# A change to a kernel

A Trainium2 kernel in raw Bass. Each change is traced through the code before it is run; then its result is given, and at the end why.

## The inputs

From the reference program:

~~~python
D_MODEL = 2048
BATCH = 1
SEQ = 256
DEPTH = 2
CHUNK = 64
N_A_LAYERS = DEPTH // 2
N_B_LAYERS = DEPTH - N_A_LAYERS
HG_KDIM = 128
HG_HEADS = D_MODEL // HG_KDIM
HG_VDIM = D_MODEL // HG_HEADS
HG_FDIM = HG_HEADS * HG_KDIM
HG_BLOCK = CHUNK // 4
FOX_HDIM = 128
FOX_HEADS = D_MODEL // FOX_HDIM
Q_BLOCK = 128
FORGET_BIAS_INIT = 2.0
EPS = 1e-6
DEPTH_2 = 1
RNN_WIDTH = D_MODEL
RNN_BLOCKS = 16
CONV_WIDTH = 4
RG_C = 8.0
N_HEADS = 16
HEAD_DIM = D_MODEL // N_HEADS
KV_RANK = 512
IDX_HEADS = 16
IDX_DIM = 64
TOPK_MAX = 256
PEER_HEADS = 8
PEER_KEYS = 128
PEER_EXPERTS = PEER_KEYS * PEER_KEYS
PEER_QDIM = 256
PEER_TOPK = 16
PEER_CHUNK = 128
SPLITS = (RNN_WIDTH, N_HEADS * HEAD_DIM, KV_RANK, IDX_HEADS * IDX_DIM, IDX_DIM, IDX_HEADS, D_MODEL, D_MODEL)
IN_WIDTH = sum(SPLITS)
_drawn_inputs = setup_inputs
def setup_inputs(seed=0):
    out = dict(first_inputs(seed))
    for name, value in second_inputs(seed + 1).items():
        if name != "x":
            out[name + "_2"] = value
    return out
def setup_inputs(seed=0):
    import zlib
    import numpy as np
    out = dict(_drawn_inputs(seed))
    spreads = {}
    factors = {'k_norm_w': 3.372,
     'b_q_norm_w': 3.721,
     'b_out_norm_w': 2.962,
     'rg_ba_2': 19.397,
     'rg_bx_2': 11.483,
     'kv_norm_g_2': 4.129,
     'idx_ln_g_2': 3.333,
     'idx_ln_b_2': 5.631,
     'conv_b_2': 3.027,
     'norm_ffn_g_2': 3.403}
    for name, (base, spread) in spreads.items():
        noise = np.random.default_rng([zlib.crc32(name.encode()), seed]).standard_normal(out[name].shape)
        drawn = base * np.exp(spread * noise) if base else spread * noise
        out[name] = __import__('jax').numpy.asarray(drawn.astype(out[name].dtype))
    for name, factor in factors.items():
        out[name] = (out[name] * factor).astype(out[name].dtype)
    return out
~~~

## The kernel

This version passes the check below. Parts that the changes do not touch are left out, as marked.

~~~python
from contextlib import ExitStack
import concourse.bass as bass
from concourse import mybir
ALU = mybir.AluOpType
ACT = mybir.ActivationFunctionType
AX = mybir.AxisListType
F32 = mybir.dt.float32
F32R = mybir.dt.float32r
I32 = mybir.dt.int32
U32 = mybir.dt.uint32
ds = bass.ds
P = 128
D = 2048
T = 256
KC = D // P
NT = T // P
# ... lines 17 to 19 left out
W2 = 2 * T
EPS = 1e-6
HD_SCALE = float(P) ** -0.5
# ... lines 23 to 29 left out
IDX_DIM = 64
TOPK = min(256, T // 4)
RG_C = 8.0
# ... lines 33 to 56 stand in the diff
SPLIT_AT = {"A": 0, "F": 8, "C": 24, "Q": 32}
MIX_AT = {"A": 0, "F": PAIRS, "C": 2 * PAIRS}
def past_zero(value):
    return not isinstance(value, int) or value > 0
# ... lines 61 to 67 stand in the diff
            return stack.enter_context(nc.sbuf_tensor(name, shape, dt))
        def sem(name):
            return ctx.enter_context(nc.semaphore(name))
        def sb(name, shape, dt=F32):
            return sb_in(ctx, name, shape, dt)
# ... lines 73 to 81 stand in the diff
        ones = sb("ones", [P, P])
        eps = sb("eps", [P, 1])
        lb = sb("lb", [P, KC])
        omlb = sb("omlb", [P, KC])
        rg_c = sb("rg_c", [P, KC])
        qw = sb("qw", [P, 1])
# ... lines 88 to 97 stand in the diff
        lo_ready = sem("lo_ready")
        mm_done = sem("mm_done")
        pool_passed = sem("pool_passed")
        sp_passed = sem("sp_passed")
        params_in = sem("params_in")
        bias_in = sem("bias_in")
        x_in = sem("x_in")
        consts_ready = sem("consts_ready")
        lb_e_ready = sem("lb_e_ready")
# ... lines 107 to 119 left out
        def per_stage(stage, names):
            return {n: sem(f"{stage}_{n}") for n in names.split()}
# ... lines 122 to 126 left out
        sX = per_stage("X", "ckv_read csq_ready css_done crs_ready ckv_ready kw_ready kc_ready krs_ready "
                            "kn_ready kt_done kt_ready qi_ready rel_done relu_ready relu_used")
# ... lines 129 to 139 stand in the diff
        q_a = sb_in(m, "q_a", [P, W2])
        QL = [sb_in(m, f"QL{n}", [P, W2]) for n in range(LEVELS + 1)]
        KL = [sb_in(m, f"KL{n}", [P, W2]) for n in range(LEVELS + 1)]
        TL = [sb_in(m, f"TL{n}", [P, W2 >> n]) for n in range(LEVELS)]
        lmask = sb_in(m, "lmask", [P, LEVELS, P // 2])
        AT = sb_in(m, "AT", [P, 2 * NT, P])
# ... lines 146 to 216 left out
        nmax_c = sb_in(m, "nmax_c", [P, 4])
# ... lines 218 to 263 stand in the diff
            return t[:, ds(j, n), :].rearrange("p k t -> p (k t)")
# ... lines 265 to 270 left out
        def _(eng):
            def load(i, c, src):
                if past_zero(unit(i, c, 2, 2 - 2 * RAW)):
                    eng.wait_ge(lo_ready, unit(i, c, 2, 2 - 2 * RAW))
                    eng.sem_inc(sp_passed, 1)
                eng.dma_start(raw[:, c % RAW, :], src).then_inc(w_loaded[c % RAW], 16)
            def one(w, n):
                return w[ds(n, 1)].rearrange("o p n -> p (o n)")
            def pairs(stage, sources, more=None):
                def body(i):
                    for r, (w, at) in enumerate(sources):
                        for j in range(2):
                            load(i, BASE[stage] + 2 * r + j, one(w, i * 2 + (at + j)))
                        if r == 1 and more is not None:
                            more(i)
# ... lines 286 to 303 left out
            def small(i):
# ... lines 305 to 309 left out
                for j in range(2):
                    eng.dma_start(uk[:, j], w_uk[ds(i * 2 + j, 1)].rearrange("h (c p) d -> p (h c) d", p=P)).then_inc(sC["small_in"], 16)
                    eng.dma_start(uv[:, :, j], w_uv[ds(i * 2 + j, 1)].rearrange("h (c p) d -> p (h c) d", p=P)).then_inc(sC["small_in"], 16)
                for dst, src in ((wa, rg_wa), (wx, rg_wx)):
                    eng.dma_start(dst[:, :, :], src[ds(i * 2, 2)].rearrange("n c d -> c n d")).then_inc(sC["small_in"], 16)
            pairs("C", [(w_in_c, 0), (w_in_c, HEADS), (w_in_c, 2 * HEADS), (w_in_c, 3 * HEADS)], small)
            row("OC", w_out_c, KC)
# ... lines 317 to 329 stand in the diff
            eng.memset(eps[:, :], EPS)
# ... lines 331 to 334 left out
            eng.affine_select(out=ident[:, :], in_=ident[:, :], pattern=[[-1, P]], compare_op=ALU.not_equal, fill=1.0,
                              base=0, channel_multiplier=1)
# ... lines 337 to 339 left out
            for l in range(LEVELS):
                h, nb = 1 << l, P >> (l + 1)
                v = lmask[:, l, :].rearrange("p (b r) -> p b r", r=h)
                eng.affine_select(out=v, in_=v, pattern=[[-2 * h, nb], [0, h]], compare_op=ALU.is_ge, fill=0.0,
                                  base=0, channel_multiplier=1)
            eng.drain()
            for l in range(LEVELS):
                h, nb = 1 << l, P >> (l + 1)
                v = lmask[:, l, :].rearrange("p (b r) -> p b r", r=h)
# ... lines 349 to 355 stand in the diff
                    k = slice(half * KC // 2, (half + 1) * KC // 2)
                    eng.wait_ge(hi_ready, i * (2 * RAW) + (2 * c + half + 1))
                    eng.tensor_tensor(wl[c % 2][:, k, :], raw[:, c % RAW, :].rearrange("p (k n) -> p k n", k=KC)[:, k, :],
                                      wh[c % 2][:, k, :].bitcast(F32), ALU.subtract).then_inc(lo_ready, 1)
            with eng.Fori(0, ALL_UNITS // RAW) as i:
                for c in range(RAW):
# ... lines 362 to 398 stand in the diff
                h_, l_ = wh[c % 2], wl[c % 2]
                for half in range(2):
                    eng.wait_ge(lo_ready, unit(i, c, 2, half + 1))
                    for k in range(half * KC // 2, (half + 1) * KC // 2):
                        if fresh is not None and k % 2 == 0:
                            eng.wait_ge(fresh[0], fresh[1] + k // 2 + 1)
                        eng.matmul(out, h_[:, k, :], high[:, k, :], start=(k == 0), stop=False)
                        eng.matmul(out, h_[:, k, :], low[:, k, :], start=False, stop=False)
                        last = eng.matmul(out, l_[:, k, :], high[:, k, :], start=False, stop=(k == KC - 1))
                    last.then_inc(mm_done, 1)
# ... lines 409 to 411 left out
            def product_tok(i, c, out, high, low, n=P, fresh=None):
                h_, l_ = wh[c % 2], wl[c % 2]
                for half in range(2):
                    eng.wait_ge(lo_ready, unit(i, c, 2, half + 1))
                    for k in range(half * KC // 2, (half + 1) * KC // 2):
                        if fresh is not None and k % 2 == 0:
                            eng.wait_ge(fresh[0], fresh[1] + k // 2 + 1)
                        for t in range(NT):
                            tt = slice(t * P, (t + 1) * P)
                            eng.matmul(out[t], high[:, k, tt], h_[:, k, 0:n], start=(k == 0 and t == 0), stop=False,
                                       skip_group_check=True)
                            eng.matmul(out[t], high[:, k, tt], l_[:, k, 0:n], start=False, stop=False, skip_group_check=True)
                            last = eng.matmul(out[t], low[:, k, tt], h_[:, k, 0:n], start=False, stop=(k == KC - 1),
                                              skip_group_check=True)
# ... lines 426 to 687 left out
            out_projection("OC", "C", "Q")
# ... lines 689 to 704 stand in the diff
                    eng.wait_ge(s["kt_ready"], 1)
                if past_zero(g - 1):
                    eng.wait_ge(s["sc_ready"], g - 1)
# ... lines 708 to 711 left out
                last.then_inc(s["sc_done"], 1)
            for g in range(PEER_HEADS):
                if past_zero(g - 3):
                    eng.wait_ge(s["qp_ready"], g - 3)
                for j in range(2):
                    product(0, BASE["Q"] + 2 * g + j, B[g % 4][:, j * T:(j + 1) * T], hh, hl,
                            (hl_ready, SPLIT_AT["Q"]) if g == 0 and j == 0 else None)
# ... lines 719 to 742 stand in the diff
                eng.activation(out, src, ACT.Ln, bias=eps[0:out.shape[0], 0:1], scale=scale)
                eng.drain()
                return eng.activation(out, out, ACT.Exp, scale=-0.5)
            def high_part(i, c):
                eng.wait_ge(w_loaded[c % RAW], i * (PER_PAIR // RAW * 16) + (c // RAW + 1) * 16)
                for half in range(2):
                    k = slice(half * KC // 2, (half + 1) * KC // 2)
                    if past_zero(unit(i, c, 2, half - 3)):
                        eng.wait_ge(mm_done, unit(i, c, 2, half - 3))
                    eng.activation(wh[c % 2][:, k, :], raw[:, c % RAW, :].rearrange("p (k n) -> p k n", k=KC)[:, k, :],
                                   ACT.Copy).then_inc(hi_ready, 1)
# ... lines 754 to 943 left out
            for g in range(4):
# ... lines 945 to 947 left out
                eng.activation(qi[:, g % 2, :], B[3 if g % 2 == 0 else 0][:, :], ACT.Copy,
                               scale=float(IDX_DIM) ** -0.5).then_inc(s["qi_ready"], 1)
# ... lines 950 to 953 left out
            def c_body(i, first):
# ... lines 955 to 963 left out
                eng.activation(qT_c[:, :, :].rearrange("p h t -> p (h t)"), B[1][:, :], ACT.Copy,
                               scale=HD_SCALE).then_inc(s["q_ready"], 1)
# ... lines 966 to 1000 left out
            out_stage("OC", "Q")
# ... lines 1002 to 1017 stand in the diff
                eng.activation(qp[:, g % 2, :, :].rearrange("p n t -> p (n t)"), B[g % 4][:, :], ACT.Copy).then_inc(s["qp_ready"], 1)
            def keep_scores(g):
                eng.wait_ge(s["sc_done"], g + 1)
                eng.activation(S12[:, :, g, :], B[4 + g % 2][:, :].rearrange("p (t n) -> p t n", t=NT), ACT.Copy).then_inc(s["sc_ready"], 1)
            for g in range(PEER_HEADS):
# ... lines 1023 to 1061 stand in the diff
                eng.wait_ge(rstd_ready, NORM_AT[name] + 1)
                for n, (dst, high, weight) in enumerate(outs):
# ... lines 1064 to 1090 left out
            lam = prm[:, PRM["lam"]:PRM["lam"] + KC]
# ... lines 1092 to 1129 left out
            def decays(i):
# ... lines 1131 to 1141 left out
                for l in range(LEVELS):
# ... lines 1143 to 1145 left out
                    k0_, k1_ = halves(KL[l][:, :], h), halves(KL[l + 1][:, :], h)
# ... lines 1147 to 1354 left out
            outputs_low("C", PAIRS - 1, 1)
# ... lines 1356 to 1367 stand in the diff
                    eng.max(vals[n][:, 0:8], src[n])
                eng.drain()
                for n in range(len(src)):
                    eng.max_index(inds[n][:, 0:8], vals[n][:, 0:8], src[n])
                    eng.match_replace(scratch[n], vals[n][:, 0:8], src[n], TAKEN)
                eng.drain()
                for n in range(len(src)):
                    eng.max(vals[n][:, 8:16], scratch[n])
                eng.drain()
# ... lines 1377 to 1389 stand in the diff
                    eng.tensor_copy(work[n][:, :], S12[:, tile, ds(h, 1), n * P:(n + 1) * P].rearrange("p o k -> p (o k)"))
                eng.drain()
# ... lines 1392 to 1414 stand in the diff
                eng.tensor_copy(gsum[:, 0, :], t_[:, :, 0])
                eng.drain()
                eng.tensor_tensor(t_, t_, gsum[:, 0, :].unsqueeze(2).broadcast_to(k), ALU.subtract).then_inc(s["sub_ready"], 1)
                eng.wait_ge(s["gexp_ready"], tile + 1)
                eng.tensor_reduce(gsum[:, 0, :], t_, AX.X, ALU.add)
                eng.drain()
                eng.reciprocal(gsum[:, 1, :], gsum[:, 0, :])
# ... lines 1422 to 1471 stand in the diff
    from concourse.bass_utils import run_bass_kernel_spmd
# ... lines 1473 to 1477 left out
    def wide(v):
        return np.reshape(v, (KC, P)).T
# ... lines 1480 to 1486 stand in the diff
    i_q = 2 * D + KV_RANK
    i_k = i_q + IDX_HEADS * IDX_DIM
    i_g = i_k + IDX_DIM + IDX_HEADS
    arrays = {
# ... lines 1491 to 1496 left out
        "w_latent": units(w_c[:, 2 * D:i_q]), "w_ikey": units(w_c[:, i_k:i_g]), "w_iquery": units(w_c[:, i_q:i_k]),
# ... lines 1498 to 1510 stand in the diff
~~~

## The check

Each version is built for the chip and then run in the instruction-level simulator with its race detector on. The run must end, and the outputs must be finite and agree with the reference within bounds. A version can fail by a data race, a semaphore race, a deadlock, NaN or inf, wrong values, a read of memory that it has not written, or a refusal by the build. The simulator fills memory that was never written with NaN and refuses most reads of bytes that still belong to an earlier tile. The race detector takes semaphore waits and drains, with what follows from them, as order. Queue order serves between TensorE's matmuls and transposes, except in the row-tile case below; on another engine it does not order a compute instruction's write after an earlier compute instruction's read, whatever the distance. It also counts as data races, when nothing orders them, two engines on one PSUM bank and 32-partition quadrant, reads included; two matmuls from different row tiles of one tiling mode into one bank and quadrant; and two Pool instructions in which different Q7 cores both read or both write the same 16 partitions, the cores being counted from each operand's start partition. A wait on an engine's compute instruction covers its earlier compute instructions. Most reads of SBUF or PSUM bytes last written under another tensor's name are refused, padding included.

## Change 1, to the kernel above

~~~diff
--- before.py
+++ after.py
@@ -33,24 +33,29 @@
 PEER_HEADS = 8
 PEER_TOPK = 16
 SLOTS_PER_TOKEN = PEER_HEADS * PEER_TOPK
-GB = 4
+BJ = 32
+BLOCKS = P // BJ
+TG = T // BJ
+FH = KC // 2
 PRM = {}
 for _n in ("a_norm", "a_lb", "a_onorm", "kv_norm", "b_norm", "b_onorm", "mix", "cw0", "cw1", "cw2", "cw3",
-           "cb", "ba", "bx", "lam", "ffn"):
+           "cb", "ba", "bx", "lam", "ffn", "fin"):
     PRM[_n] = len(PRM) * KC
-PRM["k_norm"] = 16 * KC
+PRM["k_norm"] = 17 * KC
 PRM["q_norm"] = PRM["k_norm"] + 1
 PRM["ckv"] = PRM["q_norm"] + 1
 PRM["idx_g"] = PRM["ckv"] + RC
 PRM["idx_b"] = PRM["idx_g"] + 1
 NPRM = PRM["idx_b"] + 1
-UNITS = {"A": 64, "OA": 16, "FG": 1, "F": 64, "OF": 16, "X": 13, "C": 64, "OC": 16, "Q": 16}
+UNITS = {"A": 64, "OA": 16, "FG": 1, "F": 64, "OF": 16, "X": 13, "C": 64, "OC": 16, "Q": 16,
+         "U0": 32, "U1": 32, "V0": 32, "U2": 32, "V1": 32, "U3": 32, "V2": 32, "V3": 32}
 BASE = {}
 _n = 0
 for _k, _v in UNITS.items():
     BASE[_k] = _n
     _n += _v
 ALL_UNITS = _n
+PEER_ORDER = [(_k[0], int(_k[1])) for _k in UNITS if _k[0] in "UV"]
 PER_PAIR = 8
 RAW = 4
 NORM_AT = {"A": 0, "F": 1, "C": 2, "Q": 3}
@@ -61,7 +66,7 @@
 def unit(i, c, per_unit, more):
     return i * (PER_PAIR * per_unit) + (c * per_unit + more)
 def program(nc, x_fm, prm_h, f_bias_h, w_in_a, w_out_a, w_fgate, w_kv, w_in_b, w_out_b, w_latent, w_ikey, w_iquery, w_in_c,
-            rg_wa, rg_wx, w_uk, w_uv, w_out_c, w_q, keys1, keys2, peer_u, peer_v, g_ffn, g_fin, out):
+            rg_wa, rg_wx, w_uk, w_uv, w_out_c, w_q, keys1, keys2, peer_u, peer_v, out):
     ctx = ExitStack()
     with ctx:
         def sb_in(stack, name, shape, dt=F32):
@@ -73,9 +78,8 @@
         xT = sb("xT", [P, KC, T])
         hh = sb("hh", [P, KC, T], F32R)
         hl = sb("hl", [P, KC, T], F32R)
-        oT = sb("oT", [P, KC, T])
         raw = sb("raw", [P, RAW, KC * P])
-        iota16 = sb("iota16", [P, PEER_TOPK])
+        iota = sb("iota", [P, P])
         prm = sb("prm", [P, NPRM])
         fbias = sb("fbias", [HEADS, 1])
         ident = sb("ident", [P, P])
@@ -88,10 +92,11 @@
         sp = sb("sp", [P, 8, KC])
         tri = sb("tri", [P, SC])
         rstd = sb("rstd", [P, T])
-        sq = sb("sq", [P, 2, W2])
-        wsets = ExitStack()
-        wh = [sb_in(wsets, f"wh{n}", [P, KC, P], F32R) for n in range(2)]
-        wl = [sb_in(wsets, f"wl{n}", [P, KC, P], F32R) for n in range(2)]
+        wh = [sb(f"wh{n}", [P, KC, P], F32R) for n in range(2)]
+        wl = [sb(f"wl{n}", [P, KC, P], F32R) for n in range(2)]
+        layers = ExitStack()
+        oT = sb_in(layers, "oT", [P, KC, T])
+        sq = sb_in(layers, "sq", [P, 2, W2])
         B = [ctx.enter_context(nc.psum_tensor(f"bank{b}", [P, 512], F32)) for b in range(8)]
         w_loaded = [sem(f"w_loaded{s}") for s in range(RAW)]
         hi_ready = sem("hi_ready")
@@ -129,11 +134,9 @@
         sC = per_stage("C", "small_in xr_read xc_ready rg_done ri_read la_ready ex_ready prod_ready root_ready q_ready "
                             "kv_done kT_ready v_ready rsig_ready asig_ready mix_ready s_done nmax_ready e_done "
                             "p_ready pt_done pt_ready o_done o_read")
-        sQ = per_stage("Q", "keys_in kt_done kt_ready xtr_done xtok_ready g_in tss_ready trs_ready htok_ready "
-                            "qp_ready sc_done sc_ready idx0_ready idx1_ready sub_ready gexp_ready z_ready "
-                            "g_ready diag_ready idx_u_copied idx_v_copied dots_done acc_done fss_ready frs_ready fin_ready stored")
-        u_loaded = [sem(f"u_loaded{b}") for b in range(GB)]
-        v_loaded = [sem(f"v_loaded{b}") for b in range(GB)]
+        sQ = per_stage("Q", "keys_in kt_done kt_ready qp_ready sc_done sc_ready sub_ready gexp_ready routed rt_done "
+                            "ghi_ready slots_ready z_read pairs_ready g_done gated ah_ready al_ready x_added "
+                            "zsq_ready zss_done zrs_ready y_ready stored")
         m = ExitStack()
         f0 = sb_in(m, "f0", [P, W2])
         k0 = sb_in(m, "k0", [P, W2])
@@ -218,46 +221,44 @@
         rsum_c = sb_in(m, "rsum_c", [P, 4])
         rinv_c = sb_in(m, "rinv_c", [P, 4])
         m.close()
-        wsets.close()
+        layers.close()
         m = ExitStack()
-        vrows = sb_in(m, "vrows", [P, GB, D])
-        x_tok = sb_in(m, "x_tok", [P, NT, D])
-        h_tok = sb_in(m, "h_tok", [P, NT, D])
-        keys = sb_in(m, "keys", [P, 2, P])
-        keysT = sb_in(m, "keysT", [P, 2, P])
-        gffn = sb_in(m, "gffn", [P, D])
-        gfin = sb_in(m, "gfin", [P, D])
-        tstat = sb_in(m, "tstat", [P, 4, NT])
-        qp = sb_in(m, "qp", [P, 2, 2, T])
-        work = [sb_in(m, f"work{n}", [P, P]) for n in range(2)]
-        rest = [sb_in(m, f"rest{n}", [P, P]) for n in range(2)]
-        vtop = sb_in(m, "vtop", [P, 2, PEER_TOPK])
-        itop = sb_in(m, "itop", [P, 2, PEER_TOPK], U32)
-        itopf = sb_in(m, "itopf", [P, 2, PEER_TOPK])
-        cand = sb_in(m, "cand", [P, PEER_TOPK * PEER_TOPK])
-        cand2 = sb_in(m, "cand2", [P, PEER_TOPK * PEER_TOPK])
-        ctop = sb_in(m, "ctop", [P, PEER_TOPK])
-        cpos = sb_in(m, "cpos", [P, PEER_TOPK], U32)
-        cab = sb_in(m, "cab", [P, 2, PEER_TOPK], U32)
-        cabf = sb_in(m, "cabf", [P, 2, PEER_TOPK])
-        onehot = sb_in(m, "onehot", [P, 2, PEER_TOPK, PEER_TOPK])
-        epart = sb_in(m, "epart", [P, 2, PEER_TOPK])
-        tops = sb_in(m, "tops", [P, NT, PEER_HEADS, PEER_TOPK])
-        gsum = sb_in(m, "gsum", [P, 2, PEER_HEADS])
-        expert = sb_in(m, "expert", [P, NT, SLOTS_PER_TOKEN], I32)
-        idx_u = sb_in(m, "idx_u", [P, GB], I32)
-        idx_v = sb_in(m, "idx_v", [P, GB], I32)
-        z4 = sb_in(m, "z4", [P, GB])
-        g4 = sb_in(m, "g4", [P, GB])
-        act4 = sb_in(m, "act4", [P, GB])
-        diag = sb_in(m, "diag", [P, GB, P])
-        fss = sb_in(m, "fss", [P, 8])
+        act = sb_in(m, "act", [P, 1, BJ, T])
+        r = ExitStack()
+        S12 = sb_in(r, "S12", [P, NT, PEER_HEADS, 2 * P])
+        keys = sb_in(r, "keys", [P, 2, P])
+        keysT = sb_in(r, "keysT", [P, 2, P])
+        qp = sb_in(r, "qp", [P, 2, 2, T])
+        work = [sb_in(r, f"work{n}", [P, P]) for n in range(2)]
+        rest = [sb_in(r, f"rest{n}", [P, P]) for n in range(2)]
+        vtop = sb_in(r, "vtop", [P, 2, PEER_TOPK])
+        itop = sb_in(r, "itop", [P, 2, PEER_TOPK], U32)
+        itopf = sb_in(r, "itopf", [P, 2, PEER_TOPK])
+        epart = sb_in(r, "epart", [P, 2, PEER_TOPK])
+        cand = sb_in(r, "cand", [P, PEER_TOPK * PEER_TOPK])
+        ctop = sb_in(r, "ctop", [P, PEER_TOPK])
+        cpos = sb_in(r, "cpos", [P, PEER_TOPK], U32)
+        cab = sb_in(r, "cab", [P, 2, PEER_TOPK], U32)
+        cabf = sb_in(r, "cabf", [P, 2, PEER_TOPK])
+        onehot = sb_in(r, "onehot", [P, 2, PEER_TOPK, PEER_TOPK])
+        cand2 = onehot[:, 0].rearrange("p a b -> p (a b)")
+        tops = sb_in(r, "tops", [P, NT, PEER_HEADS, PEER_TOPK])
+        place = sb_in(r, "place", [P, NT, 2, SLOTS_PER_TOKEN])
+        gsum = sb_in(r, "gsum", [P, 2, PEER_HEADS])
+        r.close()
+        act_odd = sb_in(m, "act_odd", [P, 1, BJ, T])
+        acts = [act, act_odd]
+        slotT = sb_in(m, "slotT", [P, 2, T])
+        g_hi = sb_in(m, "g_hi", [P, T], F32R)
+        g_lo = sb_in(m, "g_lo", [P, T])
+        hot_a = [sb_in(m, f"hot_a{n}", [P, TG, P], F32R) for n in range(2)]
+        gate_hi = [sb_in(m, f"gate_hi{n}", [P, TG, BJ], F32R) for n in range(2)]
+        gate_lo = [sb_in(m, f"gate_lo{n}", [P, TG, BJ], F32R) for n in range(2)]
+        ah = [sb_in(m, f"ah{n}", [P, 2, T], F32R) for n in range(2)]
+        al = [sb_in(m, f"al{n}", [P, 2, T], F32R) for n in range(2)]
         m.close()
-        S12 = oT[:, :, :].rearrange("p (n h) t -> p n h t", n=NT)
-        sq_scr = xT[:, 0:8, :].rearrange("p k t -> p (k t)")
-        y_tok = [xT[:, 8 * n:8 * n + 8, :].rearrange("p k t -> p (k t)") for n in range(NT)]
-        ubuf = [raw[:, b, :] for b in range(GB)]
-        vbuf = [vrows[:, b, :] for b in range(GB)]
+        y = act[:, 0].rearrange("p (h j) t -> p h j t", h=2)[:, 0]
+        zsq = act[:, 0, 2 * FH:2 * FH + 4, :].rearrange("p (n k) t -> p n (k t)", n=2)
         def col(name, j):
             return prm[:, ds(j + PRM[name], 1)] if not isinstance(j, int) else prm[:, PRM[name] + j:PRM[name] + j + 1]
         def chunk(t, j, n=1):
@@ -317,13 +318,17 @@
             eng.wait_ge(mixed, MIX_AT["C"] + PAIRS)
             for n, k_ in enumerate((keys1, keys2)):
                 eng.dma_start(keys[:, n, :], k_).then_inc(sQ["keys_in"], 16)
-            eng.dma_start(gffn[:, :], g_ffn.broadcast_to([P, D])).then_inc(sQ["g_in"], 16)
-            eng.dma_start(gfin[:, :], g_fin.broadcast_to([P, D])).then_inc(sQ["g_in"], 16)
             row("Q", w_q, KC)
-            for tile in range(NT):
-                eng.wait_ge(sQ["fin_ready"], tile + 1)
-                eng.dma_start(out[tile * P:(tile + 1) * P, :], y_tok[tile]).then_inc(sQ["stored"], 16)
-            eng.wait_ge(sQ["stored"], 16 * NT)
+            def block_of(name, table, b):
+                with eng.Fori(0, BJ // PER_PAIR) as i:
+                    for c in range(PER_PAIR):
+                        load(i, BASE[f"{name}{b}"] + c, one(table, i * PER_PAIR + (b * BJ + c)))
+            for name, b in PEER_ORDER:
+                block_of(name, peer_u if name == "U" else peer_v, b)
+            for c in range(FH):
+                eng.wait_ge(sQ["y_ready"], c + 1)
+                eng.dma_start(out[:, 2 * c:2 * c + 2, :], y[:, 2 * c:2 * c + 2, :]).then_inc(sQ["stored"], 16)
+            eng.wait_ge(sQ["stored"], 16 * FH)
         @block.gpsimd
         def _(eng):
             eng.memset(ones[:, :], 1.0)
@@ -349,7 +354,7 @@
                 last = eng.affine_select(out=v, in_=v, pattern=[[2 * h, nb], [0, h]], compare_op=ALU.is_ge, fill=0.0,
                                          base=h - 1, channel_multiplier=-1)
             eng.drain().then_inc(consts_ready, 1)
-            eng.iota(iota16[:, :], pattern=[[1, PEER_TOPK]], base=0, channel_multiplier=0,
+            eng.iota(iota[:, :], pattern=[[1, P]], base=0, channel_multiplier=0,
                      allow_small_or_imprecise_dtypes=True).then_inc(consts_ready, 1)
             def low_part(i, c):
                 for half in range(2):
@@ -362,37 +367,6 @@
                     low_part(i, c)
             for c in range(ALL_UNITS % RAW):
                 low_part(ALL_UNITS // RAW, c)
-            eng.wait_ge(mm_done, 2 * ALL_UNITS)
-            def gather(idx, j, tile, table, bufs, used, copied, landed):
-                n = tile * (SLOTS_PER_TOKEN // GB) + j
-                for b in range(GB):
-                    if past_zero((n - 1) * GB + b + 1):
-                        eng.wait_ge(used, (n - 1) * GB + b + 1)
-                    eng.tensor_copy(idx[:, b:b + 1], expert[:, tile, ds(j * GB + b, 1)]).then_inc(copied, 1)
-                    eng.wait_ge(copied, n * GB + b + 1)
-                    eng.sem_inc(pool_passed, 1)
-                    eng.indirect_dma_start(out=bufs[b], out_offset=None, in_=table,
-                                           in_offset=bass.IndirectOffsetOnAxis(ap=idx[:, b:b + 1], axis=0)
-                                           ).then_inc(landed[b], 16)
-            def gather_u(tile, j):
-                gather(idx_u, j, tile, peer_u, ubuf, sQ["dots_done"], sQ["idx_u_copied"], u_loaded)
-            def gather_v(tile, j):
-                gather(idx_v, j, tile, peer_v, vbuf, sQ["acc_done"], sQ["idx_v_copied"], v_loaded)
-            turns = SLOTS_PER_TOKEN // GB
-            eng.wait_ge(sQ["idx0_ready"], PEER_HEADS)
-            gather_u(0, 0)
-            gather_u(0, 1)
-            gather_v(0, 0)
-            with eng.Fori(2, turns) as j:
-                gather_u(0, j)
-                gather_v(0, j - 1)
-            eng.wait_ge(sQ["idx1_ready"], PEER_HEADS)
-            gather_u(1, 0)
-            gather_v(0, turns - 1)
-            with eng.Fori(1, turns) as j:
-                gather_u(1, j)
-                gather_v(1, j - 1)
-            gather_v(1, turns - 1)
         @block.tensor
         def _(eng):
             def product(i, c, out, high, low, fresh=None):
@@ -689,16 +663,8 @@
             s = sQ
             eng.wait_ge(s["keys_in"], 32)
             for n in range(2):
-                last = eng.transpose(B[5][:, n * P:(n + 1) * P], keys[:, n, :], ident[:, :])
+                last = eng.transpose(B[6][:, n * P:(n + 1) * P], keys[:, n, :], ident[:, :])
             last.then_inc(s["kt_done"], 1)
-            for n in range(2 * 4):
-                t, quarter = n // 4, n % 4
-                b = 6 + n % 2
-                if past_zero(n - 1):
-                    eng.wait_ge(s["xtok_ready"], n - 1)
-                for c in range(4):
-                    last = eng.transpose(B[b][:, c * P:(c + 1) * P], xT[:, 4 * quarter + c, t * P:(t + 1) * P], ident[:, :])
-                last.then_inc(s["xtr_done"], 1)
             def key_scores(g):
                 eng.wait_ge(s["qp_ready"], g + 1)
                 if g == 0:
@@ -719,24 +685,73 @@
                 if g >= 1:
                     key_scores(g - 1)
             key_scores(PEER_HEADS - 1)
-            def accumulate(tile, j, final):
-                n = tile * (SLOTS_PER_TOKEN // GB) + j
-                for b in range(GB):
-                    eng.wait_ge(s["diag_ready"], n * GB + b + 1)
-                    eng.wait_ge(v_loaded[b], (n + 1) * 16)
-                    for c in range(4):
-                        last = eng.matmul(B[4 * tile + c][:, :], diag[:, b, :], vbuf[b][:, c * 512:(c + 1) * 512],
-                                          start=False, stop=(final and b == GB - 1), skip_group_check=True)
-                    last.then_inc(s["acc_done"], 1)
-            eng.wait_ge(s["xtok_ready"], 8)
-            eng.wait_ge(s["sc_ready"], PEER_HEADS)
-            for tile in range(NT):
-                for c in range(4):
-                    eng.matmul(B[4 * tile + c][:, :], ident[:, :], x_tok[:, tile, c * 512:(c + 1) * 512],
-                               start=True, stop=False, skip_group_check=True)
-                with eng.Fori(0, SLOTS_PER_TOKEN // GB - 1) as j:
-                    accumulate(tile, j, False)
-                accumulate(tile, SLOTS_PER_TOKEN // GB - 1, True)
+            def spread(b, i, c):
+                n = i * PER_PAIR + (b * BJ + c)
+                eng.wait_ge(s["pairs_ready"], n + 1)
+                if past_zero(b * BJ + c - 1):
+                    eng.wait_ge(s["gated"], n - 1)
+                for t in range(TG):
+                    o = B[6 + c % 2][:, t * BJ:(t + 1) * BJ]
+                    eng.matmul(o, hot_a[c % 2][:, t, :], gate_hi[c % 2][:, t, :], start=True, stop=False)
+                    last = eng.matmul(o, hot_a[c % 2][:, t, :], gate_lo[c % 2][:, t, :], start=False, stop=True)
+                last.then_inc(s["g_done"], 1)
+            def dots(b, i, c):
+                n = i * PER_PAIR + (b * BJ + c)
+                if past_zero(b * BJ + c - 1):
+                    eng.wait_ge(s["z_read"], n - 1)
+                product(i, BASE[f"U{b}"] + c, B[4 + c % 2][:, 0:T], hh, hl)
+            def u_block(b):
+                def body(i):
+                    for c in range(PER_PAIR):
+                        dots(b, i, c)
+                        if b >= 1:
+                            spread(b - 1, i, c)
+                body(0)
+                if b == 0:
+                    eng.wait_ge(s["sc_ready"], PEER_HEADS)
+                with eng.Fori(1, BJ // PER_PAIR) as i:
+                    body(i)
+            def v_block(b):
+                with eng.Fori(0, 2) as f:
+                    for c in range(BJ // 2):
+                        k0_ = BASE[f"V{b}"] + c
+                        eng.wait_ge(s["al_ready"], f * (BJ // 2) + (b * BJ + c + 1))
+                        for j in range(2):
+                            eng.wait_ge(lo_ready, unit(f * 2, k0_, 2, j + 1))
+                            for k in range(FH):
+                                if c == 0 and j == 0 and k % 2 == 0 and b >= 1:
+                                    eng.wait_ge(s["x_added"], f * 4 + (8 * b - 4 + k // 2 + 1))
+                                o = B[k // 2][:, (k % 2) * T:(k % 2 + 1) * T]
+                                h_, l_ = wh[k0_ % 2][:, j * FH + k, :], wl[k0_ % 2][:, j * FH + k, :]
+                                final = c == BJ // 2 - 1 and j == 1
+                                eng.matmul(o, h_, ah[c % 2][:, j, :], start=(c == 0 and j == 0 and k % 2 == 0), stop=False,
+                                           skip_group_check=True)
+                                eng.matmul(o, h_, al[c % 2][:, j, :], start=False, stop=False, skip_group_check=True)
+                                last = eng.matmul(o, l_, ah[c % 2][:, j, :], start=False, stop=final, skip_group_check=True)
+                            last.then_inc(mm_done, 1)
+                        if b == BLOCKS - 2:
+                            spread(BLOCKS - 1, f * 2, c)
+            u_block(0)
+            eng.wait_ge(s["routed"], 1)
+            for t in range(NT):
+                for n in range(2):
+                    eng.transpose(B[6 + t][:, n * P:(n + 1) * P], place[:, t, n, :], ident[:, :])
+                last = eng.transpose(B[6 + t][:, 2 * P:3 * P], tops[:, t].rearrange("p h k -> p (h k)"), ident[:, :])
+            last.then_inc(s["rt_done"], 1)
+            eng.wait_ge(s["slots_ready"], 1)
+            u_block(1)
+            v_block(0)
+            u_block(2)
+            v_block(1)
+            u_block(3)
+            v_block(2)
+            v_block(3)
+            for g in range(FH):
+                eng.wait_ge(s["zsq_ready"], g + 1)
+                for c in range(2):
+                    last = eng.matmul(B[4][:, 0:T], ones[:, :], zsq[:, g % 2, c * T:(c + 1) * T],
+                                      start=(g == 0 and c == 0), stop=(g == FH - 1 and c == 1))
+                last.then_inc(s["zss_done"], 1)
         @block.scalar
         def _(eng):
             def rsqrt(out, src, scale):
@@ -1002,16 +1017,10 @@
             stream_norm("Q", [hh])
             s = sQ
             eng.wait_ge(s["kt_done"], 1)
-            eng.activation(keysT[:, :, :].rearrange("p n k -> p (n k)"), B[5][:, 0:2 * P], ACT.Copy).then_inc(s["kt_ready"], 1)
-            for n in range(8):
-                t, quarter = n // 4, n % 4
-                eng.wait_ge(s["xtr_done"], n + 1)
-                eng.activation(x_tok[:, t, quarter * 512:(quarter + 1) * 512], B[6 + n % 2][:, :], ACT.Copy).then_inc(s["xtok_ready"], 1)
-            eng.drain()
+            eng.activation(keysT[:, :, :].rearrange("p n k -> p (n k)"), B[6][:, 0:2 * P], ACT.Copy).then_inc(s["kt_ready"], 1)
             def evacuate(g):
-                for c in (2 * g + 2, 2 * g + 3):
-                    if c < UNITS["Q"]:
-                        high_part(0, BASE["Q"] + c)
+                high_part(0, BASE["Q"] + 2 * g + 2)
+                high_part(0, BASE["Q"] + 2 * g + 3)
                 eng.wait_ge(mm_done, 2 * (BASE["Q"] + 2 * g + 2))
                 if past_zero(g - 1):
                     eng.wait_ge(s["sc_done"], g - 1)
@@ -1023,39 +1032,52 @@
                 evacuate(g)
                 if g >= 1:
                     keep_scores(g - 1)
-                if g < NT:
-                    eng.activation(sq_scr, x_tok[:, g, :], ACT.Square, accum_out=tstat[:, 0, g:g + 1])
-                    eng.drain()
-                    rsqrt(tstat[:, 1, g:g + 1], tstat[:, 0, g:g + 1], 1.0 / D).then_inc(s["trs_ready"], 1)
             keep_scores(PEER_HEADS - 1)
             def gate_exp(tile):
                 eng.wait_ge(s["sub_ready"], tile + 1)
                 t_ = tops[:, tile].rearrange("p h k -> p (h k)")
                 eng.activation(t_, t_, ACT.Exp).then_inc(s["gexp_ready"], 1)
-            def gelu(tile, j):
-                n = tile * (SLOTS_PER_TOKEN // GB) + j
-                eng.wait_ge(s["z_ready"], n + 1)
-                eng.activation(g4[:, :], z4[:, :], ACT.Gelu).then_inc(s["g_ready"], 1)
+            def gelus(b, i):
+                for c in range(PER_PAIR):
+                    high_part(i, BASE[f"U{b}"] + c + 2)
+                    eng.wait_ge(mm_done, unit(i, BASE[f"U{b}"] + c, 2, 2))
+                    eng.activation(acts[b % 2][:, 0, ds(i * PER_PAIR + c, 1), :].rearrange("p o t -> p (o t)"),
+                                   B[4 + c % 2][:, 0:T], ACT.Gelu).then_inc(s["z_read"], 1)
+            def act_high(b, f, c):
+                eng.wait_ge(mm_done, unit(f * 2, BASE[f"V{b}"] + c, 2, -2))
+                eng.activation(ah[c % 2][:, :, :], acts[b % 2][:, 0, 2 * c:2 * c + 2, :], ACT.Copy).then_inc(s["ah_ready"], 1)
+            def v_highs(b):
+                eng.wait_ge(s["gated"], (b + 1) * BJ)
+                with eng.Fori(0, 2) as f:
+                    act_high(b, f, 0)
+                    act_high(b, f, 1)
+                    for c in range(BJ // 2):
+                        if b < BLOCKS - 1 or c < BJ // 2 - 2:
+                            high_part(f * 2, BASE[f"V{b}"] + c + 2)
+                        if c < BJ // 2 - 2:
+                            act_high(b, f, c + 2)
+            with eng.Fori(0, 3) as i:
+                gelus(0, i)
             gate_exp(0)
-            with eng.Fori(0, PEER_HEADS) as j:
-                gelu(0, j)
             gate_exp(1)
-            with eng.Fori(PEER_HEADS, SLOTS_PER_TOKEN // GB) as j:
-                gelu(0, j)
-            def final_norm(tile):
-                eng.wait_ge(s["acc_done"], (tile + 1) * SLOTS_PER_TOKEN)
-                for c in range(4):
-                    eng.activation(x_tok[:, tile, c * 512:(c + 1) * 512], B[4 * tile + c][:, :], ACT.Square,
-                                   accum_out=fss[:, 4 * tile + c:4 * tile + c + 1])
-                eng.drain().then_inc(s["fss_ready"], 1)
-                eng.wait_ge(s["tss_ready"], tile + 1)
-                rsqrt(tstat[:, 3, tile:tile + 1], tstat[:, 2, tile:tile + 1], 1.0 / D).then_inc(s["frs_ready"], 1)
-            gelu(1, 0)
-            gelu(1, 1)
-            final_norm(0)
-            with eng.Fori(2, SLOTS_PER_TOKEN // GB) as j:
-                gelu(1, j)
-            final_norm(1)
+            gelus(0, 3)
+            eng.wait_ge(s["rt_done"], 1)
+            for t in range(NT):
+                last = eng.activation(g_hi[:, t * P:(t + 1) * P], B[6 + t][:, 2 * P:3 * P], ACT.Copy)
+            last.then_inc(s["ghi_ready"], 1)
+            for name, b in PEER_ORDER[1:]:
+                if name == "U":
+                    with eng.Fori(0, BJ // PER_PAIR) as i:
+                        gelus(b, i)
+                else:
+                    v_highs(b)
+            for g in range(FH):
+                eng.wait_ge(s["x_added"], 8 * BLOCKS - 8 + g + 1)
+                if past_zero(g - 1):
+                    eng.wait_ge(s["zss_done"], g - 1)
+                eng.activation(zsq[:, g % 2, :], chunk(xT, 2 * g, 2), ACT.Square).then_inc(s["zsq_ready"], 1)
+            eng.wait_ge(s["zss_done"], FH)
+            rsqrt(rstd[:, :], B[4][:, 0:T], 1.0 / D).then_inc(s["zrs_ready"], 1)
         @block.vector
         def _(eng):
             def stream_norm(name, outs):
@@ -1356,12 +1378,6 @@
             add_to_stream("OC", "Q")
             stream_norm("Q", [(hl, hh, "ffn")])
             s = sQ
-            eng.wait_ge(s["g_in"], 32)
-            for t in range(NT):
-                eng.wait_ge(s["trs_ready"], t + 1)
-                last = eng.scalar_tensor_tensor(out=h_tok[:, t, :], in0=x_tok[:, t, :], scalar=tstat[:, 1, t:t + 1], in1=gffn[:, :],
-                                                op0=ALU.mult, op1=ALU.mult)
-            eng.drain()
             eng.wait_ge(consts_ready, 2)
             def top16(vals, inds, src, scratch):
                 for n in range(len(src)):
@@ -1377,13 +1393,20 @@
                 for n in range(len(src)):
                     eng.max_index(inds[n][:, 8:16], vals[n][:, 8:16], scratch[n])
                 eng.drain()
-            def pick(n, table, where):
+            def pick(tables, wheres, outs):
                 k = [P, PEER_TOPK, PEER_TOPK]
-                eng.tensor_tensor(onehot[:, n], where.unsqueeze(2).broadcast_to(k), iota16[:, :].unsqueeze(1).broadcast_to(k), ALU.is_equal)
-                eng.drain()
-                eng.tensor_tensor(onehot[:, n], onehot[:, n], table.unsqueeze(1).broadcast_to(k), ALU.mult)
-                eng.drain()
-                eng.tensor_reduce(epart[:, n, :], onehot[:, n], AX.X, ALU.add)
+                for n in range(2):
+                    eng.tensor_tensor(onehot[:, n], wheres[n].unsqueeze(2).broadcast_to(k),
+                                      iota[:, 0:PEER_TOPK].unsqueeze(1).broadcast_to(k), ALU.is_equal)
+                eng.drain()
+                for n in range(2):
+                    eng.tensor_tensor(onehot[:, n], onehot[:, n], tables[n].unsqueeze(1).broadcast_to(k), ALU.mult)
+                eng.drain()
+                for n in range(2):
+                    eng.tensor_reduce(epart[:, n, :], onehot[:, n], AX.X, ALU.add)
+                eng.drain()
+                for n in range(2):
+                    eng.tensor_copy(outs[n], epart[:, n, :])
             def route(tile, h):
                 eng.wait_ge(s["sc_ready"], h + 1)
                 for n in range(2):
@@ -1392,23 +1415,20 @@
                 top16([vtop[:, 0, :], vtop[:, 1, :]], [itop[:, 0, :], itop[:, 1, :]], [work[0][:, :], work[1][:, :]],
                       [rest[0][:, :], rest[1][:, :]])
                 k = [P, PEER_TOPK, PEER_TOPK]
-                eng.tensor_scalar(itopf[:, 0, :], itop[:, 0, :], float(P), None, ALU.mult)
-                eng.tensor_copy(itopf[:, 1, :], itop[:, 1, :])
+                eng.tensor_copy(itopf[:, :, :], itop[:, :, :])
                 eng.tensor_tensor(cand[:, :].rearrange("p (a b) -> p a b", a=PEER_TOPK), vtop[:, 0, :].unsqueeze(2).broadcast_to(k),
                                   vtop[:, 1, :].unsqueeze(1).broadcast_to(k), ALU.add)
                 eng.drain()
-                top16([ctop[:, :]], [cpos[:, :]], [cand[:, :]], [cand2[:, :]])
+                top16([ctop[:, :]], [cpos[:, :]], [cand[:, :]], [cand2])
                 eng.tensor_scalar(cab[:, 0, :], cpos[:, :], 4, None, ALU.logical_shift_right)
                 eng.tensor_scalar(cab[:, 1, :], cpos[:, :], PEER_TOPK - 1, None, ALU.bitwise_and)
                 eng.drain()
                 eng.tensor_copy(cabf[:, :, :], cab[:, :, :])
                 eng.drain()
-                for n in range(2):
-                    pick(n, itopf[:, n, :], cabf[:, n, :])
-                eng.drain()
-                eng.tensor_tensor(expert[:, tile, ds(h * PEER_TOPK, PEER_TOPK)], epart[:, 0, :], epart[:, 1, :], ALU.add)
+                pick([itopf[:, n, :] for n in range(2)], [cabf[:, n, :] for n in range(2)],
+                     [place[:, tile, n, ds(h * PEER_TOPK, PEER_TOPK)] for n in range(2)])
                 eng.tensor_copy(tops[:, tile, ds(h, 1), :].rearrange("p o k -> p (o k)"), ctop[:, :])
-                eng.drain().then_inc(s["idx0_ready"] if tile == 0 else s["idx1_ready"], 1)
+                eng.drain()
             def gates(tile):
                 k = [P, PEER_HEADS, PEER_TOPK]
                 t_ = tops[:, tile]
@@ -1422,50 +1442,91 @@
                 eng.drain()
                 eng.tensor_tensor(t_, t_, gsum[:, 1, :].unsqueeze(2).broadcast_to(k), ALU.mult)
                 eng.drain()
-            def dots(tile, j):
-                n = tile * (SLOTS_PER_TOKEN // GB) + j
-                for b in range(GB):
-                    eng.wait_ge(u_loaded[b], (n + 1) * 16)
-                    if b == 0:
-                        if past_zero(n):
-                            eng.wait_ge(s["g_ready"], n)
-                    eng.tensor_tensor_reduce(out=ubuf[b], in0=ubuf[b], in1=h_tok[:, tile, :], scale=1.0, scalar=0.0,
-                                             op0=ALU.mult, op1=ALU.add, accum_out=z4[:, b:b + 1]).then_inc(s["dots_done"], 1)
-                eng.drain().then_inc(s["z_ready"], 1)
-                eng.wait_ge(s["g_ready"], n + 1)
-                eng.tensor_tensor(act4[:, :], g4[:, :], tops[:, tile].rearrange("p h k -> p (h k)")[:, ds(j * GB, GB)], ALU.mult)
-                eng.drain()
-                for b in range(GB):
-                    if past_zero((n - 1) * GB + b + 1):
-                        eng.wait_ge(s["acc_done"], (n - 1) * GB + b + 1)
-                    eng.tensor_scalar(diag[:, b, :], ident[:, :], act4[:, b:b + 1], None, ALU.mult).then_inc(s["diag_ready"], 1)
+            def pair_rows(b, i, c):
+                n, p_ = i * PER_PAIR + (b * BJ + c), c % 2
+                if past_zero(b * BJ + c - 1):
+                    eng.wait_ge(s["g_done"], n - 1)
+                tt = ds(i * (PER_PAIR * TG) + c * TG, TG)
+                ka, kb = [P, TG, P], [P, TG, BJ]
+                eng.tensor_tensor(gate_lo[p_][:, :, :], slotT[:, 1, tt].unsqueeze(2).broadcast_to(kb),
+                                  iota[:, b * BJ:(b + 1) * BJ].unsqueeze(1).broadcast_to(kb), ALU.is_equal)
+                eng.tensor_tensor(hot_a[p_][:, :, :], slotT[:, 0, tt].unsqueeze(2).broadcast_to(ka),
+                                  iota[:, :].unsqueeze(1).broadcast_to(ka), ALU.is_equal)
+                eng.drain()
+                one_b = gate_lo[p_][:, :, :].bitcast(F32)
+                eng.tensor_tensor(gate_hi[p_][:, :, :], one_b, g_hi[:, tt].bitcast(F32).unsqueeze(2).broadcast_to(kb), ALU.mult)
+                eng.drain()
+                eng.tensor_tensor(gate_lo[p_][:, :, :], one_b, g_lo[:, tt].unsqueeze(2).broadcast_to(kb),
+                                  ALU.mult).then_inc(s["pairs_ready"], 1)
+            def gate(b, i, c):
+                n = i * PER_PAIR + (b * BJ + c)
+                eng.wait_ge(s["g_done"], n + 1)
+                part = acts[b % 2][:, 0, :, ds(i * (PER_PAIR * TG) + c * TG, TG)]
+                eng.tensor_tensor(part, B[6 + c % 2][:, 0:TG * BJ].rearrange("p (t b) -> p b t", b=BJ), part,
+                                  ALU.mult).then_inc(s["gated"], 1)
+            def gate_turns(b):
+                eng.wait_ge(s["z_read"], (b + 1) * BJ)
+                last_turn = BJ // PER_PAIR - 1
+                with eng.Fori(0, last_turn) as i:
+                    for c in range(PER_PAIR):
+                        gate(b, i, c)
+                        pair_rows(b, i, c + 2)
+                for c in range(PER_PAIR):
+                    gate(b, last_turn, c)
+                    if c < PER_PAIR - 2:
+                        pair_rows(b, last_turn, c + 2)
+                    elif b < BLOCKS - 1:
+                        pair_rows(b + 1, 0, c + 2 - PER_PAIR)
+            def act_low(b, f, c):
+                eng.wait_ge(s["ah_ready"], f * (BJ // 2) + (b * BJ + c + 1))
+                eng.tensor_tensor(al[c % 2][:, :, :], acts[b % 2][:, 0, 2 * c:2 * c + 2, :], ah[c % 2][:, :, :].bitcast(F32),
+                                  ALU.subtract).then_inc(s["al_ready"], 1)
+            def add_experts(b, f):
+                eng.wait_ge(mm_done, unit(f * 2, BASE[f"V{b}"] + BJ // 2 - 1, 2, 2))
+                for n in range(4):
+                    c_ = chunk(xT, f * FH + 2 * n, 2)
+                    eng.tensor_tensor(c_, B[n][:, :], c_, ALU.add).then_inc(s["x_added"], 1)
+            def v_turns(b):
+                with eng.Fori(0, 2) as f:
+                    for c in range(BJ // 2):
+                        act_low(b, f, c)
+                    add_experts(b, f)
             with eng.Fori(0, PEER_HEADS) as h:
                 route(0, h)
             gates(0)
-            dots(0, 0)
-            route(1, 0)
-            with eng.Fori(1, PEER_HEADS) as j:
-                dots(0, j)
-                route(1, j)
+            with eng.Fori(0, PEER_HEADS) as h:
+                route(1, h)
             gates(1)
-            with eng.Fori(PEER_HEADS, SLOTS_PER_TOKEN // GB) as j:
-                dots(0, j)
-            def finish(tile, dst):
-                eng.wait_ge(s["fss_ready"], tile + 1)
-                eng.tensor_reduce(tstat[:, 2, tile:tile + 1], fss[:, 4 * tile:4 * tile + 4], AX.X, ALU.add).then_inc(s["tss_ready"], 1)
-                eng.wait_ge(s["frs_ready"], tile + 1)
-                for c in range(4):
-                    a = slice(c * 512, (c + 1) * 512)
-                    last = eng.scalar_tensor_tensor(out=dst[:, a], in0=B[4 * tile + c][:, :], scalar=tstat[:, 3, tile:tile + 1],
-                                                    in1=gfin[:, a], op0=ALU.mult, op1=ALU.mult)
-                last.then_inc(s["fin_ready"], 1)
-            dots(1, 0)
-            dots(1, 1)
-            finish(0, y_tok[0])
-            with eng.Fori(2, SLOTS_PER_TOKEN // GB) as j:
-                dots(1, j)
-            eng.drain()
-            finish(1, y_tok[1])
+            eng.drain().then_inc(s["routed"], 1)
+            eng.wait_ge(s["ghi_ready"], 1)
+            for t in range(NT):
+                tt = slice(t * P, (t + 1) * P)
+                eng.tensor_copy(slotT[:, :, tt], B[6 + t][:, 0:2 * P].rearrange("p (n k) -> p n k", n=2))
+                eng.tensor_tensor(g_lo[:, tt], B[6 + t][:, 2 * P:3 * P], g_hi[:, tt].bitcast(F32), ALU.subtract)
+            eng.drain().then_inc(s["slots_ready"], 1)
+            pair_rows(0, 0, 0)
+            pair_rows(0, 0, 1)
+            gate_turns(0)
+            v_turns(0)
+            gate_turns(1)
+            v_turns(1)
+            gate_turns(2)
+            b = BLOCKS - 2
+            eng.wait_ge(s["z_read"], BLOCKS * BJ)
+            for f in range(2):
+                for c in range(BJ // 2):
+                    act_low(b, f, c)
+                    gate(b + 1, 0, f * (BJ // 2) + c)
+                    if f * (BJ // 2) + c + 2 < BJ:
+                        pair_rows(b + 1, 0, f * (BJ // 2) + c + 2)
+                add_experts(b, f)
+            v_turns(3)
+            eng.wait_ge(s["zrs_ready"], 1)
+            for g in range(FH):
+                for c in (2 * g, 2 * g + 1):
+                    last = eng.scalar_tensor_tensor(out=y[:, c, :], in0=xT[:, c, :], scalar=col("fin", c), in1=rstd[:, :],
+                                                    op0=ALU.mult, op1=ALU.mult)
+                last.then_inc(s["y_ready"], 1)
 def kernel(**inputs):
     import numpy as np
     import concourse.bacc as bacc
@@ -1480,7 +1541,7 @@
     pack = [wide(a[n][0]) for n in ("a_norm_w", "a_lb_logits", "a_out_norm_w")]
     pack += [wide(a["kv_norm_w"]), wide(a["b_norm_w"][0]), wide(a["b_out_norm_w"][0]), wide(a["norm_mix_g_2"][0])]
     pack += [wide(a["conv_w_2"][0, n]) for n in range(4)]
-    pack += [wide(a[n][0]) for n in ("conv_b_2", "rg_ba_2", "rg_bx_2", "rg_lambda_2", "norm_ffn_g_2")]
+    pack += [wide(a[n][0]) for n in ("conv_b_2", "rg_ba_2", "rg_bx_2", "rg_lambda_2", "norm_ffn_g_2")] + [wide(a["norm_final_g_2"])]
     pack += [a["k_norm_w"].reshape(P, 1), a["b_q_norm_w"].reshape(P, 1), a["kv_norm_g_2"].reshape(RC, P).T]
     pack += [np.concatenate([a[n][0], a[n][0]]).reshape(P, 1) for n in ("idx_ln_g_2", "idx_ln_b_2")]
     w_c = a["w_in_2"][0]
@@ -1498,13 +1559,14 @@
         "w_in_c": np.concatenate([units(w_c[:, c:c + D]) for c in (0, D, i_g, i_g + D)]),
         "rg_wa": a["rg_wa_2"][0], "rg_wx": a["rg_wx_2"][0],
         "w_uk": a["w_uk_2"][0], "w_uv": a["w_uv_2"][0], "w_out_c": units(a["w_o_2"][0]), "w_q": units(a["peer_wq_2"][0]),
-        "keys1": a["peer_keys1_2"][0], "keys2": a["peer_keys2_2"][0], "peer_u": a["peer_u_2"][0], "peer_v": a["peer_v_2"][0],
-        "g_ffn": a["norm_ffn_g_2"], "g_fin": a["norm_final_g_2"].reshape(1, D),
+        "keys1": a["peer_keys1_2"][0], "keys2": a["peer_keys2_2"][0],
+        "peer_u": a["peer_u_2"][0].reshape(P, P, KC, P).transpose(1, 3, 2, 0).reshape(P, P, KC * P),
+        "peer_v": a["peer_v_2"][0].reshape(P, BLOCKS, BJ // 2, 2, 2, D // 2).transpose(1, 4, 2, 0, 3, 5).reshape(P, P, D),
     }
     arrays = {k: np.ascontiguousarray(v) for k, v in arrays.items()}
     nc = bacc.Bacc("TRN2", target_bir_lowering=False, num_devices=1)
     aps = {k: nc.dram_tensor(k, v.shape, F32, kind="ExternalInput").ap() for k, v in arrays.items()}
-    out = nc.dram_tensor("out", (T, D), F32, kind="ExternalOutput").ap()
+    out = nc.dram_tensor("out", (P, KC, T), F32, kind="ExternalOutput").ap()
     program(nc, out=out, **aps)
     r = run_bass_kernel_spmd(nc, [arrays], core_ids=[0])
-    return r.results[0]["out"].reshape(1, T, D)
+    return r.results[0]["out"].transpose(2, 1, 0).reshape(1, T, D)
~~~

### Trace

1. The diff in order.
   - Constants: BJ=32, BLOCKS=4, TG=8, FH=8. `prm` gains "fin". Eight 32-unit blocks are added in the order U0 U1 V0 U2 V1 U3 V2 V3.
   - SBUF: `wh`/`wl` become permanent, while `oT` and `sq` move to the `layers` stack. `iota` grows to [P,128]. New peer buffers are act, S12, place, act_odd, slotT, g_hi, g_lo, hot_a, gate_hi, gate_lo, ah and al.
   - SP: the two gain loads go. Peer tables stream through `raw`, and `y` is stored in 8 pieces.
   - Pool: the gathers go.
   - PE: the key transpose moves to B[6] and the x transposes go. `dots` writes B[4]/B[5], `spread` B[6]/B[7], `v_block` B[0..3], and the last norm B[4].
   - ACT: Gelu reads B[4]/B[5], `act_high` writes ah, and the final square and rsqrt are new.
   - DVE: routing fills `place`. Then come one-hot rows, gating, act_low, the add into xT, and y.
   - Host: tables are rearranged and the output becomes feature-major.

2. Space in the peer phase. xT, hh and hl take 49152 bytes, raw 32768, and wh/wl 32768, which makes 114688. The printed small buffers are ones 512, iota 512, prm 280*4=1120, ident 512, sp 512, rstd 1024 and about 204 more: 4396, plus tri. act takes 32768. After `r.close()`: act_odd 32768, slotT 2048, g_hi and g_lo 2048, hot_a 8192, gates 4096, ah and al 8192, together 57344. The sum is 209196 plus tri, against about 208 KiB. The remaining bytes, about 3,600, cover tri (SC=384, 1536 bytes). The earlier phases grow by only 512 bytes.

3. Weight pipeline. Q starts at unit 254, U0 at 270, and the end is 526. `evacuate(7)` calls `high_part` for Q+16 and Q+17, which are U0+0 and U0+1. `gelus` then runs two ahead, U0+31 reaching U1+1. `v_highs` with f=1, c=15 reaches unit 33 of its block, the next block's second. V3 stops at c<14. Pool runs 131*4+2=526 units. The counts agree.

4. V blocks. Could f=1 of block 0 overwrite B[0..3] while `add_experts(0,0)` reads them? The x_added wait needs b>=1. However, PE waits `al_ready` >= 17, and `act_low(0,1,0)` follows the four adds on DVE, so that wait covers them. For b=1, f=0 the x_added waits begin at 5, matching the fifth add. ah reuse at c waits mm_done at 2*unit-2, which is the end of unit c-2. al inherits this through `ah_ready`.

5. Spread. Its gated wait is guarded by `past_zero(b * BJ + c - 1)`, so block 0 with i>=1 and c=0 or 1 has no such wait. Take n=8: `pairs_ready` >= 9 comes from `pair_rows(0,0,8)`, issued after `gate` 6 on DVE. Gate 6 is therefore finished before B[6] is rewritten. In the vector loop the argument of `pair_rows` is c+2, at least 2, so its g_done wait is always present there.

6. Dots has the same guard, and the question must be asked again. The code is `if past_zero(b * BJ + c - 1): eng.wait_ge(s["z_read"], n - 1)`. For b=0, i=1, c=0 it evaluates -1, so there is no wait. Unit 8 writes B[4], which Gelu 6 reads. Does `lo_ready` help? In `gelus`, `high_part(i, BASE + c + 2)` comes before the Gelu of c, so `high_part` of unit 8 precedes Gelu 6. PE's `lo_ready` wait therefore reaches back only to Gelu 5. The last z_read wait, at unit 7, is >= 6, again Gelu 5. The mm_done waits inside `high_part` concern PE's own progress. Nothing orders Gelu 6's read of B[4] before unit 8's write.

7. Unit 9 (c=1) evaluates 0 and also skips its wait. `high_part` of 9 is issued before Gelu 7, which reads B[5], so this pair is unordered too. Both repeat at i=2 and 3. A middle unit, n=12, waits z_read >= 11, which covers Gelu 10, its bank's reader. Blocks 1 to 3 always wait, since b*BJ is at least 32.

8. The first trip of U0. `body(0)` runs before `eng.wait_ge(s["sc_ready"], PEER_HEADS)`. Scores of g=6 sit in B[4] and of g=7 in B[5]. PE issues `key_scores(7)`, which waits qp_ready >= 8 and sc_ready >= 6, covering keep_scores 0 to 5. Then `dots(0,0,0)` writes B[4] with start=True. ACT's order is `evacuate(7)`, `keep_scores(6)`, `keep_scores(7)`. The high part of U0+0 lies in `evacuate(7)`, so `lo_ready` for that unit does not imply `keep_scores(6)`, which reads all of B[4]. Neither does qp_ready 8.

9. U0+1 writes B[5] with z_read argument 0, so it has no wait either, and `keep_scores(7)` reads B[5]. The first z_read wait is at unit 2 (>= 1), and it covers both evacuations too late. The Trainium skill's PSUM page says engines must be kept apart by semaphore per bank and quadrant, and that a PE write beside a ScalarE read there is a collision. The first dots and the retained score reads are exactly such a pair.

10. Remaining places. The B[6] key transpose takes over a bank that PE wrote at this same point before, and `kt_ready` precedes later use. y occupies act slots 0..15 and zsq slots 16..19, so they are disjoint. B[4] in the final norm follows all Gelus, since the chain through x_added comes after them. In `v_block(2)`, spread(3) needs pair rows 96 and 97, which `gate_turns(2)` makes, so no cycle appears. Operands written as F32R are read by DVE through `.bitcast(F32)`, and GpSimd touches no PSUM.

11. Weighing. No build refusal or deadlock appears in the printed lines. The first fault met is the missing order between `keep_scores(6)` on B[4] and `dots(0,0,0)`, followed by the Gelu reads at units 8 and 9. These lack order on every schedule, whatever the timing, so a detector that takes order from semaphores should report a PSUM race. Wrong scores would be only a possible later effect.

Verdict before the run: it fails with a data race (chance of passing: 6 in 100).

### Result

The version failed with a data race.

~~~text
PsumBankConflict: PSUM bank conflict (core 0): PE WRITE(bank4) and the earlier Activation READ(bank4) both use PSUM bank 4, partitions 0-31, and nothing orders them: the earlier instruction is Activation instruction #1051 and engine PE is only synchronized with Activation instructions through #1050.
Prior Instruction I-18885 : ACT Activation wait:S[Q_sc_done]>=7 out=[dt.float32@S12_set+1536:[[4096, 128], [2048, 2], [1, 256]]] in=[dt.float32@bank4_set:[[512, 128], [1, 512]], 0, 1, 0] func=ActivationFunctionType.Copy  update:S[Q_sc_ready]++1
Current Instruction I-9020 :  PE Matmult wait:S[lo_ready]>=541 out=[dt.float32@bank4_set:[[512, 128], [1, 256]]] in=[dt.float32r@hh_set:[[4096, 128], [1, 256]], dt.float32r@wh0_set:[[2048, 128], [1, 128]]] start_tensor_calc=True stop_tensor_calc=False tile_size=(128, 128) tile_position=(0, 0) 
~~~

## Trying a fix

Step 8 found this: the bank4 write waiting `lo_ready` 541 is `dots(0,0,0)`, and Activation #1051, filling `S12` after `sc_done` 7, is `keep_scores(6)`. The `sc_ready` wait must precede `body(0)`. Steps 6 and 7 need their guard to test `n`; step 5 clears `spread`.

~~~diff
--- before.py
+++ after.py
@@ -698,5 +698,5 @@
             def dots(b, i, c):
                 n = i * PER_PAIR + (b * BJ + c)
-                if past_zero(b * BJ + c - 1):
+                if past_zero(n - 1):
                     eng.wait_ge(s["z_read"], n - 1)
                 product(i, BASE[f"U{b}"] + c, B[4 + c % 2][:, 0:T], hh, hl)
@@ -707,7 +707,7 @@
                         if b >= 1:
                             spread(b - 1, i, c)
-                body(0)
                 if b == 0:
                     eng.wait_ge(s["sc_ready"], PEER_HEADS)
+                body(0)
                 with eng.Fori(1, BJ // PER_PAIR) as i:
                     body(i)
~~~

Waiting for eight evacuations first orders both score banks before the first dots. ScalarE reaches `keep_scores(7)` without needing any U0 product, so no cycle arises. With a loop register `n - 1` is no int, so units 8 and 9 wait for 7 and 8 Gelus, which cover their banks' readers. The remaining risk is a second fault later in the long peer phase, whose instructions the stopped run had not reached; a recount of its waits finds none. Chance of passing: 80 in 100.

The patched version deadlocked.

~~~text
DeadlockException: Deadlock detected!
simulate(): machine quiescent with 8 timeline(s) still parked — deadlock:
  Core 0: ACT waits for PE, PE waits for PL, PL waits for ACT.
  The program has branches, so an instruction said to be still to come may never run.
  Core 0: ACT is stuck at I-20255 (Activation, kernel.py:767): mm_done (Sem106) is 1020 and must be >= 1021. PE I-16623 (Matmult, kernel.py:730) adds 1 on each pass of its loop, and PE is stuck in that loop at I-23471; 31 more instructions would add to it.
  Core 0: PE is stuck at I-23471 (FusedRegOps, just before kernel.py:727): lo_ready (Sem105) is 1020 and must be >= 1021. PL I-1500 (TensorTensor, kernel.py:363) adds 1 on each pass of its loop, and PL is stuck in that loop at I-1516; 11 more instructions would add to it.
[cut]
~~~

### A second try, on top of the first

The bank race is gone; a second fault that it hid shows in the cut message. PE wants `lo_ready` 1021, the first half of unit 510. `BASE["V3"]` is 494, so that is V3+16. In `v_highs(3)` the test `c < BJ // 2 - 2` drops c=14 and c=15 on both passes of the loop over f. Only f=1 ends the stream; at f=0 these prepare V3+16 and V3+17. ScalarE instead goes to unit 512, whose first half waits `mm_done` 2*512-3=1021. Pool lacks the conversion of 510, and PE lacks Pool's low part. Step 3 counted the stop once only. A repair must skip the two only at f=1. A Python `if` on the loop register cannot decide that, so V3 takes its two passes unrolled; blocks 0 to 2 keep their loop.

~~~diff
--- before.py
+++ after.py
@@ -1049,12 +1049,18 @@
             def v_highs(b):
                 eng.wait_ge(s["gated"], (b + 1) * BJ)
-                with eng.Fori(0, 2) as f:
+                def body(f, more):
                     act_high(b, f, 0)
                     act_high(b, f, 1)
                     for c in range(BJ // 2):
-                        if b < BLOCKS - 1 or c < BJ // 2 - 2:
+                        if more or c < BJ // 2 - 2:
                             high_part(f * 2, BASE[f"V{b}"] + c + 2)
                         if c < BJ // 2 - 2:
                             act_high(b, f, c + 2)
+                if b < BLOCKS - 1:
+                    with eng.Fori(0, 2) as f:
+                        body(f, True)
+                else:
+                    body(0, True)
+                    body(1, False)
             with eng.Fori(0, 3) as i:
                 gelus(0, i)
~~~

V3 now converts units 496 to 511 on its first pass and 512 to 525 on its second, following 494 and 495 from `v_highs(2)`. That makes 526 conversions, equal to the loads, Pool's 131*4+2 units and PE's products. Each conversion waits only for a unit two earlier, so no new cycle appears. What remains untried is the rest of V3, the final norm and the stores; their waits and slots read as consistent, and the numeric comparison is the larger unknown. Chance of passing: 86 in 100.

The patched version passed the check.

The run confirms both cures at the check: V3+16 and V3+17 now get their conversions, and the final norm, the stores and the outputs pass; the patched version was not run on a chip. Waiting for all eight scores before U0+0 gives up its overlap with `keep_scores(7)`, whose bank is B[5], not B[4]. The `past_zero(n - 1)` hunk follows from the code, but no run tested it alone. "a recount of its waits finds none" was false: the deadlock followed. "Each conversion waits only for a unit two earlier" is too: `high_part` also waits `w_loaded`.

## Why change 1 failed

The rule that decides the first fault is in its message and in the Trainium skill's PSUM page: TensorE writing a bank and quadrant while ScalarE reads it raises `PSUM_COLLISION`, and the read may return wrong data. On silicon the collision takes effect only if the two overlap. In the earlier kernel, `eng.wait_ge(s["sc_ready"], PEER_HEADS)` stood before the first matmul that reused these banks after the key scores.

The second fault breaks another rule: units on one counted stream are consumed in order, so every unit must be converted once, in that order. A skipped unit does not shorten the stream.

The trace in hindsight. The forecast of a data race was right. Step 8 decided it with the exact pair.

False steps:
- Step 3, "The counts agree": Pool's 526 is right, but the code gave ACT only 524 conversions, because the `c < BJ // 2 - 2` test in `v_highs(3)` also applied at f=0. The run after the first try deadlocked there.
- Step 11, "No build refusal or deadlock appears in the printed lines": that deadlock does.

The Gelu races of steps 6 and 7 hold in the code, though no run showed them, since the first run stopped before them.

To carry over. When a new phase reuses PSUM banks, check that its first write to each bank is ordered after the previous phase's last read of that bank, since a semaphore raised by work issued before that read does not cover it. In a runtime loop that prefetches ahead, also count the units made on the last trip and on the earlier ones separately.
